# A change to a kernel

A Trainium2 kernel in Tile for eight cores. Each change is traced through the code before it is run; then its result is given, and at the end why.

## The inputs

From the reference program:

~~~python
D_MODEL = 1024
BATCH = 1
SEQ = 1024
DEPTH = 1
D_MIX = D_MODEL
D_SSM = D_MIX // 2
SSM_GROUP = 16
N_SSM_GROUPS = D_SSM // SSM_GROUP
SSM_STATE = 64
N_DIR = 2
D_FOURIER = D_MIX - D_SSM
N_FOURIER_HEADS = 4
FOURIER_HEAD_DIM = D_FOURIER // N_FOURIER_HEADS
D_FF = 2816
CONV_WIDTH = 3
RMS_EPS = 1e-6
DT_MIN = 1e-3
DT_MAX = 1e-1
kernel_name = "hymba_style_s5_fnet_convffn_encoder"
_drawn_inputs = setup_float32
def setup_float32(seed: int = 0) -> dict:
    key = jax.random.key(0)
    ks = jax.random.split(key, 24)
    f32 = jnp.float32
    G, P, H = N_SSM_GROUPS, SSM_STATE, SSM_GROUP
    def nrm(k, shape, scale):
        return jax.random.normal(k, shape, f32) * scale
    x = jax.random.normal(ks[0], (BATCH, SEQ, D_MODEL), f32)
    g_mix = 1.0 + nrm(ks[1], (DEPTH, D_MODEL), 0.02)
    w_in = nrm(ks[2], (DEPTH, D_MODEL, D_MIX), D_MODEL ** -0.5)
    ssm_lam_re = -0.5 * jnp.exp(nrm(ks[3], (DEPTH, N_DIR, G, P), 0.05))
    n_idx = jnp.arange(P, dtype=f32)
    ssm_lam_im = math.pi * n_idx + nrm(ks[4], (DEPTH, N_DIR, G, P), 0.01)
    ssm_log_dt = jax.random.uniform(ks[5], (DEPTH, N_DIR, G), f32,
                                    math.log(DT_MIN), math.log(DT_MAX))
    b_scale = (2.0 * H) ** -0.5
    ssm_b_re = nrm(ks[6], (DEPTH, N_DIR, G, P, H), b_scale)
    ssm_b_im = nrm(ks[7], (DEPTH, N_DIR, G, P, H), b_scale)
    c_scale = P ** -0.5
    ssm_c_re = nrm(ks[8], (DEPTH, N_DIR, G, H, P), c_scale)
    ssm_c_im = nrm(ks[9], (DEPTH, N_DIR, G, H, P), c_scale)
    ssm_d = nrm(ks[10], (DEPTH, D_SSM), 1.0)
    w_glu = nrm(ks[11], (DEPTH, D_SSM, D_SSM), D_SSM ** -0.5)
    b_glu = nrm(ks[12], (DEPTH, D_SSM), 0.02)
    w_fourier = nrm(ks[13], (DEPTH, N_FOURIER_HEADS, FOURIER_HEAD_DIM, FOURIER_HEAD_DIM),
                    FOURIER_HEAD_DIM ** -0.5)
    w_out = nrm(ks[14], (DEPTH, D_MIX, D_MODEL), D_MIX ** -0.5)
    g_ffn = 1.0 + nrm(ks[15], (DEPTH, D_MODEL), 0.02)
    w_up = nrm(ks[16], (DEPTH, D_MODEL, 2 * D_FF), D_MODEL ** -0.5)
    conv_w = nrm(ks[17], (DEPTH, CONV_WIDTH, 2 * D_FF), CONV_WIDTH ** -0.5)
    conv_b = nrm(ks[18], (DEPTH, 2 * D_FF), 0.02)
    w_down = nrm(ks[19], (DEPTH, D_FF, D_MODEL), D_FF ** -0.5)
    g_final = 1.0 + nrm(ks[20], (D_MODEL,), 0.02)
    return {
        "x": x, "g_mix": g_mix, "w_in": w_in,
        "ssm_lam_re": ssm_lam_re, "ssm_lam_im": ssm_lam_im, "ssm_log_dt": ssm_log_dt,
        "ssm_b_re": ssm_b_re, "ssm_b_im": ssm_b_im, "ssm_c_re": ssm_c_re, "ssm_c_im": ssm_c_im,
        "ssm_d": ssm_d, "w_glu": w_glu, "b_glu": b_glu, "w_fourier": w_fourier,
        "w_out": w_out, "g_ffn": g_ffn, "w_up": w_up, "conv_w": conv_w, "conv_b": conv_b,
        "w_down": w_down, "g_final": g_final,
    }
def setup_float32(seed=0):
    import zlib
    import numpy as np
    out = dict(_drawn_inputs(seed))
    spreads = {}
    factors = {'g_mix': 4.707,
     'ssm_lam_re': 8.0,
     'b_glu': 8.0,
     'g_ffn': 4.033,
     'conv_b': 4.046,
     'g_final': 2.95}
    for name, (base, spread) in spreads.items():
        noise = np.random.default_rng([zlib.crc32(name.encode()), seed]).standard_normal(out[name].shape)
        drawn = base * np.exp(spread * noise) if base else spread * noise
        out[name] = __import__('jax').numpy.asarray(drawn.astype(out[name].dtype))
    for name, factor in factors.items():
        out[name] = (out[name] * factor).astype(out[name].dtype)
    return out
def setup_inputs():
    return {k: jnp.asarray(v).astype(jnp.bfloat16) for k, v in setup_float32(0).items()}
~~~

## The kernel

This version passes the check below. Parts that the changes do not touch are left out, as marked.

~~~python
import contextlib
import math
import ml_dtypes
import numpy as np
import concourse.bass as bass
from concourse import mybir
from concourse.libnrt import get_dma_mask_from_physical
from concourse.replica_groups import PhysicalAddress, logical_to_physical_core_id
AF = mybir.ActivationFunctionType
ALU = mybir.AluOpType
BF = mybir.dt.bfloat16
F32 = mybir.dt.float32
ALL = ("core_a", "core_b", "hbm")
GROUPS = [list(range(8))]
TWO_PI = 2.0 * math.pi
NFF = 11
UPG = ((0, 2), (2, 5), (5, 7), (7, 9), (9, 11))
NOWN = 4
NEARLY = 2
EPS = 1e-6
MAGIC = 12582912.0
TURN = 2.0 * math.pi * (1 - 1e-6)
C_ID, C_CC, C_SC, C_IOTA = 0, 128, 256, 384
C_END = 512
NK = 257
def input_shard_spec():
    return {
        "ssm_lam_re": (None, None, ALL, None),
        "ssm_lam_im": (None, None, ALL, None),
        "ssm_log_dt": (None, None, ALL),
        "ssm_b_re": (None, None, ALL, None, None),
        "ssm_b_im": (None, None, ALL, None, None),
        "ssm_c_re": (None, None, ALL, None, None),
        "ssm_c_im": (None, None, ALL, None, None),
        "ssm_d": (None, ALL),
    }
# ... lines 37 to 53 left out
def _route(arm, rank):
    base = arm.logical - arm.logical % 8
    dst = logical_to_physical_core_id(base + rank)
    return PhysicalAddress.from_phys(dst), get_dma_mask_from_physical(arm.pa.phys, dst)
def kernel(tc, ins, outs):
    nc = tc.nc
    V, S, G, T = nc.vector, nc.scalar, nc.gpsimd, nc.tensor
    out = outs[0]
    c_np, cs_np, ed_np = _constants()
    cst_d = nc.inline_tensor(c_np, "cst")
# ... lines 64 to 67 left out
    with tc.sbuf_pool(name="wp", bufs=1) as wp, tc.psum_pool(name="ps", bufs=8) as pp:
        def ps(shape, dt=F32):
            return pp.tile(shape, dt, tag="b", name="b")
        sp = wp
        def sb(shape, dt, name, pool=None):
            return (pool or sp).tile(shape, dt, name=name, tag=name)
# ... lines 74 to 76 left out
        cst = sb([128, C_END], BF, "cst_sb", wp)
        gfin = sb([128, 1024], BF, "gfin", wp)
# ... lines 79 to 92 left out
        hg = sb([128, 8, 130], BF, "hg", wp)
        hn = sb([128, 8, 130], BF, "hn", wp)
        hp = sb([128, 8, 130], BF, "hp", wp)
        sq = sb([128, 8, 130], BF, "sq", wp)
        mhalf = sb([128, 8], F32, "mhalf", wp)
        dum = sb([128, 2], F32, "dum", wp)
        epst = sb([128, 1], F32, "epst", wp)
        ident = cst[:, C_ID : C_ID + 128]
        with tc.sbuf_pool(name="fp", bufs=1) as fp:
            sp = fp
            ET = mybir.EngineType
# ... lines 104 to 113 left out
            def load_in(e, k, c):
                e.dma_start(out=wv[k // 4][:] if c else win[:, k : k + 4, :], in_=w_in[:, k : k + 4, c : c + 512])
# ... lines 116 to 121 left out
            S.activation(dum[:, 0:1], dum[:, 1:2], AF.Exp)
            nc.sync.dma_start(out=cst[:], in_=cst_d[:, :])
            nc.sync.dma_start(
                out=pst[0:4, :].rearrange("g (d p) -> g d p", d=2),
                in_=ins["ssm_lam_re"][0].rearrange("d g p -> g d p"),
            )
            wf = sb([128, 4, 128], BF, "wf")
            gmx = sb([128, 8], BF, "gmx")
            pg = sb([8, 128], BF, "pg")
# ... lines 131 to 134 left out
            for ri, nm in enumerate(("ssm_b_re", "ssm_b_im")):
                for d in range(2):
# ... lines 137 to 139 left out
                    )
            nc.sync.dma_start(out=wf[:], in_=ins["w_fourier"][0].rearrange("g p c -> p g c"))
            cstg = sb([64, 2, 2, 64], BF, "cstg")
            for ri, nm in enumerate(("ssm_c_re", "ssm_c_im")):
# ... lines 144 to 150 left out
            rep16 = sb([16, 8, 16], BF, "rep16")
            dcol = sb([128, 4], F32, "dcol")
            G.dma_start(out=dc1[:], in_=ins["ssm_d"][0].rearrange("(g h) -> h g", h=16))
            dk = sb([128, 4, 128], BF, "dk")
            cs = sb([128, 8, 2 * NK], BF, "cs")
            vB = sb([128, 128], BF, "vB")
# ... lines 157 to 176 left out
            def load_small(n):
                for _ in range(n):
                    o, i = small.pop(0)
                    nc.sync.dma_start(out=o, in_=i)
            wu = ins["w_up"][0].rearrange("(k p) (b s c) -> s p b k c", p=128, b=2, s=2)
            wd = ins["w_down"][0].rearrange("(s t p) c -> s t p c", s=2, p=128)
            def load_up(n, q):
                a, b = UPG[n]
                nc.sync.dma_start(
                    out=wup[n][:, q],
                    in_=wu[bass.ds(half, 1), :, q, :, 128 * a : 128 * b].rearrange("s p k c -> (s p) k c"),
                )
# ... lines 189 to 198 left out
            CW = [sb([128, 4, 17, 16], BF, f"CW{r}") for r in range(2)]
# ... lines 200 to 202 left out
            NQ = 9
# ... lines 204 to 208 left out
            sndv = sb([128, 8, 128], BF, "sndv")
            G.tensor_copy(rep16[:], cst[0:16, C_ID : C_ID + 16].unsqueeze(1).to_broadcast([16, 8, 16]))
            w_ps = ps([128, 128])
            def keep_warm(n):
                for _ in range(n):
                    T.matmul(w_ps[:], ones[:], ones[:], start=True, stop=True)
            keep_warm(38)
            V.tensor_copy(
                pst[64:68, :].rearrange("g (d p) -> g d p", d=2),
                ld4[64:68, :].unsqueeze(2).to_broadcast([4, 2, 64]),
            )
            pps = ps([128, 128], BF)
            T.transpose(pps[:], pst[:], ident)
            keep_warm(6)
            pg_ps = ps([128, 8], BF)
            T.transpose(pg_ps[:], pg[:], cst[0:8, C_ID : C_ID + 8])
            xt_ps = [ps([128, 4, 128], BF) for _ in range(2)]
            for k in range(8):
                T.transpose(xt_ps[k // 4][:, k % 4, :], xown[:, 128 * k : 128 * k + 128], ident)
            prm = sb([128, 3, 4], F32, "prm")
            V.tensor_copy(prm[:], pps[:, 0:96].rearrange("p (k c) -> p k c", k=3)[:, :, 0:4])
            dc_ps = ps([128, 4])
            T.matmul(dc_ps[:], rep16[:].rearrange("a b c -> a (b c)"), dc1[:], start=True, stop=True)
            xT = [sb([128, 4, 128], BF, f"xT{h}") for h in range(2)]
            dt = sb([128, 4], F32, "dt")
# ... lines 234 to 240 left out
            V.tensor_add(den[:], lsq[:, 0], lsq[:, 1])
            qio = cst[:, C_IOTA : C_IOTA + NQ].unsqueeze(2).to_broadcast([128, NQ, 4])
            aq = sb([128, NQ, 4], F32, "aq")
            V.tensor_scalar_mul(ab[:, 1, :], ab[:, 1, :], 1.0 / TWO_PI)
# ... lines 245 to 260 left out
            V.tensor_mul(li[:], lam, den[:].unsqueeze(1).to_broadcast([128, 2, 4]))
            V.tensor_scalar(rd[:], th[:], MAGIC, MAGIC, ALU.add, ALU.subtract)
            V.tensor_sub(th[:], th[:], rd[:])
            S.activation(sc[:], th[:], AF.Sin, scale=TURN)
            rot = sb([128, 2, 4, 128], F32, "rot")
            kk = sb([128, 4, 128], F32, "kk")
            cio = cst[:, C_IOTA : C_IOTA + 128].unsqueeze(1).to_broadcast([128, 4, 128])
            rdec = sb([128, 4, 128], F32, "rdec")
            G.tensor_scalar_mul(hid[:], ident, 0.5)
            G.tensor_copy(rdec[:], eq[:, 8, :].unsqueeze(2).to_broadcast([128, 4, 128]))
            G.memset(rdec[:, :, 0:1], 0.0)
            G.tensor_scalar(rinv[:], ss[:], 1.0 / 1024, EPS, ALU.mult, ALU.add)
            G.tensor_tensor(rinv[:], rinv[:], mhalf[:, 0:1], ALU.pow)
            G.tensor_mul(rot[:, 1], cio, th[:, 1, 8, :].unsqueeze(2).to_broadcast([128, 4, 128]))
            V.tensor_scalar(kk[:], rot[:, 1], MAGIC, MAGIC, ALU.add, ALU.subtract)
            pw = sb([128, 2, NQ, 4], F32, "pw")
            V.tensor_mul(pw[:], sc[:], eq[:].unsqueeze(1).to_broadcast([128, 2, NQ, 4]))
            CO = [sb([128, 4, 8, 16], BF, f"CO{r}") for r in range(2)]
            SQ = [128, 4, NQ, 16]
            m1c = sb([128, 2, 4, 144], BF, "m1c")
            m2c = sb([128, 2, 4, 144], BF, "m2c")
            def bc_c(ri):
                return cc[:, ri].unsqueeze(2).to_broadcast(SQ)
            def bc_q(ri):
                return pw[:, ri].rearrange("p q g -> p g q").unsqueeze(3).to_broadcast(SQ)
            def v9(m):
                return m.rearrange("p g (j h) -> p g j h", h=16)
            nn = sb([128, 2, 4], F32, "nn")
            V.tensor_scalar_add(nn[:, 0], pw[:, 0, 1], -1.0)
            V.tensor_copy(nn[:, 1], pw[:, 1, 1])
            pwb = sb([128, 2, 8, 4], F32, "pwb")
            V.tensor_copy(pwb[0:64], pw[0:64, :, 7::-1, :])
            V.tensor_copy(pwb[64:128], pw[64:128, :, 0:8, :])
            q1 = sb([128, 2, 4], F32, "q1")
            q2 = sb([128, 2, 4], F32, "q2")
            V.tensor_mul(q1[:], nn[:], li[:, 0].unsqueeze(1).to_broadcast([128, 2, 4]))
            V.tensor_mul(q2[:], nn[:], li[:, 1].unsqueeze(1).to_broadcast([128, 2, 4]))
            qq = sb([128, 2, 4], F32, "qq")
            V.tensor_add(qq[:, 0], q1[:, 0], q2[:, 1])
            V.tensor_sub(qq[:, 1], q1[:, 1], q2[:, 0])
            b1 = sb([128, 2, 4, 16], F32, "b1")
            b2 = sb([128, 2, 4, 16], F32, "b2")
            BSH = [128, 2, 4, 16]
            V.tensor_mul(b1[:], bst[:], qq[:, 0].unsqueeze(2).unsqueeze(1).to_broadcast(BSH))
            V.tensor_mul(b2[:], bst[:], qq[:, 1].unsqueeze(2).unsqueeze(1).to_broadcast(BSH))
            bb = sb([128, 2, 4, 16], F32, "bb")
            V.tensor_sub(bb[:, 0], b1[:, 0], b2[:, 1])
            V.tensor_add(bb[:, 1], b1[:, 1], b2[:, 0])
            keep_warm(3)
            u0_ps = ps([128, 512])
            for k in range(8):
                T.matmul(u0_ps[:], xT[k // 4][:, k % 4, :], win[:, k, :], start=k == 0, stop=k == 7)
            c_ps = ps([128, 2, 64], BF)
            for ri in range(2):
                T.transpose(
                    c_ps[:, ri, :], cstg[:, ri].rearrange("q d p -> q (d p)"), cst[0:64, C_ID : C_ID + 64]
                )
            cc = sb([128, 2, 4, 16], F32, "cc")
            S.activation(sndu[:].rearrange("t s f -> t (s f)"), u0_ps[:], AF.Identity, scale=rinv[:])
            S.copy(wv[1][0:1, 0, 0:1], sndu[0:1, 0, 0:1])
            S.copy(cc[:].rearrange("p r g h -> p r (g h)"), c_ps[:])
            load_in(nc.sync, 4, 512)
            nc.sync.dma_start(out=cs[:], in_=cs_d[:, :, :])
# ... lines 324 to 326 left out
            with tc.collective(replica_groups=GROUPS, shared_outs=[utok[:], pq[:]], sems=2) as a2a:
                def exchange(n, dst, src):
                    inc = a2a.remote_dma_broadcast_einops(
                        dst[:], src[:], remote_sem=a2a.sems[n], rearrange="R (P Q) S F -> S (R P) Q F",
                        sizes={"Q": 8},
                    )
                    a2a.wait_inc(a2a.sems[n], inc, acquire=[dst[:]])
                exchange(0, utok, sndu)
                tc.no_sync_barrier()
                man = tc.manual_schedule(engines={ET.PE, ET.DVE, ET.Activation, ET.Pool, ET.SP})
                man.__enter__()
                S.copy(dcol[:], dc_ps[:])
                for g in range(4):
                    S.activation(dk[:, g, :], ident, AF.Copy, scale=dcol[:, g : g + 1])
                G.tensor_sub(rot[:, 1], rot[:, 1], kk[:])
                S.copy(bbp[:, 0, :, 112:128], bb[:, 0])
                S.mul(bbp[:, 1, :, 112:128], bb[:, 1], -1.0)
                rt = sb([128, 2, 4, 128], BF, "rt")
                S.activation(rt[:, 1], rot[:, 1], AF.Sin, scale=TURN)
                S.activation(rot[:, 0], rot[:, 1], AF.Abs)
                S.activation(rt[:, 0], rot[:, 0], AF.Sin, scale=-TURN, bias=hpi[:])
                BL = [sb([128, 4, 128], BF, f"BL{r}") for r in range(2)]
                m1 = [sb([128, 4, 128], BF, f"m1{r}") for r in range(2)]
                m2 = [sb([128, 4, 128], BF, f"m2{r}") for r in range(2)]
                SH = [128, 4, 8, 16]
                def bc_b(ri):
                    return bb[:, ri].unsqueeze(2).to_broadcast(SH)
                def bc_p(ri):
                    return pwb[:, ri].rearrange("p j g -> p g j").unsqueeze(3).to_broadcast(SH)
                def v4(m):
                    return m[:].rearrange("p g (j h) -> p g j h", h=16)
                G.tensor_mul(v4(m2[1]), bc_b(1), bc_p(0))
                V.tensor_mul(v4(m1[0]), bc_b(0), bc_p(0))
                V.tensor_mul(v4(m2[0]), bc_b(1), bc_p(1))
                V.tensor_sub(BL[0][:], m1[0][:], m2[0][:])
                utg = sb([128, 4, 8, 16], BF, "utg")
                V.tensor_copy(utg[:], utok[:].rearrange("c j (g h) -> c g j h", h=16))
                V.tensor_mul(v4(m1[1]), bc_b(0), bc_p(1))
                V.tensor_add(BL[1][:], m1[1][:], m2[1][:])
                ab_ps = [ps([128, 4, 2, 64]) for _ in range(2)]
                AB = sb([128, 4, 2, 2, 64], BF, "AB")
                for n, c in ((0, C_CC), (1, C_SC)):
                    T.matmul(
                        ab_ps[n][:].rearrange("p g s c -> p (g s c)"), cst[:, c : c + 128],
                        wf[:].rearrange("p g c -> p (g c)"), start=True, stop=True,
                    )
                vt_ps = ps([128, 4, 128])
                def project_v(h):
                    for k in range(4):
                        for g in range(4):
                            T.matmul(
                                vt_ps[:, g, :], wv[h][:, k, 128 * g : 128 * g + 128], xT[h][:, k, :],
                                start=h == 0 and k == 0 and g == 0, stop=h == 1 and k == 3, skip_group_check=True,
                            )
                project_v(0)
                bt_ps = [ps([128, 4, 128], BF) for _ in range(2)]
                BT = [sb([128, 4, 128], BF, f"BT{r}") for r in range(2)]
                u_ps = ps([128, 4, 128], BF)
                U = sb([128, 4, 128], BF, "U")
                for g in range(4):
                    T.transpose(bt_ps[0][:, g, :], BL[0][:, g, :], ident)
                S.copy(BT[0][:], bt_ps[0][:])
                for g in range(4):
                    T.transpose(u_ps[:, g, :], utg[:, g].rearrange("c j h -> c (j h)"), ident)
                V.tensor_copy(U[:], u_ps[:])
                for g in range(4):
                    T.transpose(bt_ps[1][:, g, :], BL[1][:, g, :], ident)
                S.copy(BT[1][:], bt_ps[1][:])
                G.tensor_mul(v9(m2c[:, 0]), bc_c(1), bc_q(1))
                G.tensor_mul(v9(m2c[:, 1]), bc_c(1), bc_q(0))
                V.tensor_mul(v9(m1c[:, 0]), bc_c(0), bc_q(0))
                V.tensor_mul(v9(m1c[:, 1]), bc_c(0), bc_q(1))
                e_ps = [ps([128, 4, 128]) for _ in range(2)]
                E = [sb([128, 4, 128], BF, f"E{r}") for r in range(2)]
                for ri in range(2):
                    for g in range(4):
                        T.matmul(e_ps[ri][0:64, g, :], BT[ri][:, g, 0:64], U[:, g, :], start=True, stop=True)
                        T.matmul(e_ps[ri][64:128, g, :], BT[ri][:, g, 64:128], U[:, g, ::-1], start=True, stop=True)
                    S.copy(E[ri][:], e_ps[ri][:])
                def taps(e, ri):
                    o = ALU.add if ri else ALU.subtract
                    e.tensor_tensor(CW[ri][0:64, :, 8:17, :], v9(m1c[:, ri])[0:64], v9(m2c[:, ri])[0:64], o)
                    e.tensor_tensor(CW[ri][64:128, :, 8::-1, :], v9(m1c[:, ri])[64:128], v9(m2c[:, ri])[64:128], o)
                def taps_out(e, ri):
                    e(CO[ri][0:64], CW[ri][0:64, :, 9:17, :])
                    e(CO[ri][64:128], CW[ri][64:128, :, 0:8, :])
                taps(G, 1)
                taps_out(G.tensor_copy, 1)
                cosT, sinT = rt[:, 0], rt[:, 1]
                t1 = [sb([128, 4, 128], BF, f"t1{i}") for i in range(4)]
                zin = [sb([128, 4, 128], BF, f"zin{r}") for r in range(2)]
                Z = [sb([128, 4, 128], BF, f"Z{r}") for r in range(2)]
                def scan(ri):
                    V.tensor_tensor_scan(
                        Z[ri][:].rearrange("p g c -> p (g c)"),
                        rdec[:].rearrange("p g c -> p (g c)"),
                        zin[ri][:].rearrange("p g c -> p (g c)"),
                        0.0,
                        ALU.mult,
                        ALU.add,
                    )
                V.tensor_mul(t1[0][:], E[0][:], cosT)
                V.tensor_mul(t1[2][:], E[0][:], sinT)
                V.tensor_mul(t1[1][:], E[1][:], sinT)
                V.tensor_mul(t1[3][:], E[1][:], cosT)
                V.tensor_add(zin[0][:], t1[0][:], t1[1][:])
                V.tensor_sub(zin[1][:], t1[2][:], t1[3][:])
                scan(0)
                taps(V, 0)
                for n in range(2):
                    S.copy(AB[:, :, :, n, :], ab_ps[n][:])
                project_v(1)
                vT = sb([128, 4, 128], BF, "vT")
                S.copy(vT[:], vt_ps[:])
                v_ps = [ps([128, 4, 128]) for _ in range(2)]
                for g in range(4):
                    T.matmul(
                        v_ps[g // 2][:, 2 * (g % 2) : 2 * (g % 2) + 2, :], vT[:, g, :],
                        AB[:, g].rearrange("p s n c -> p (s n c)"), start=g % 2 == 0, stop=g % 2 == 1,
                        skip_group_check=True,
                    )
                for n in range(2):
                    S.activation(sndv[:, 4 * n : 4 * n + 4, :], v_ps[n][:], AF.Identity, scale=rinv[:])
                k_ps = ps([128, 4, 128])
                def kernel(ri):
                    for j in range(8):
                        a = 7 - j
                        for g in range(4):
                            T.matmul(
                                k_ps[:, g, :], bbp[:, ri, g, 16 * a : 16 * a + 128],
                                CW[ri][:, g, 1 + a : 9 + a, :].rearrange("p q h -> p (q h)"),
                                start=False, stop=ri == 0 and j == 7, skip_group_check=True,
                            )
                for g in range(4):
                    T.matmul(k_ps[:, g, :], ident, dk[:, g, :], start=g == 0, stop=False, skip_group_check=True)
                kernel(1)
                wo = ins["w_out"][0].rearrange("(h p k) c -> h p k c", h=2, k=4)
                S.copy(wout[0:1, 4, 0:1], sndv[0:1, 4, 0:1])
                for h in (1, 0):
                    nc.sync.dma_start(out=wout[:, 4 * h : 4 * h + 4], in_=wo[h])
                    load_small(4 if h else len(small))
                S.activation(dum[:, 0:1], rt[:, 0, 0, 0:1], AF.Gelu_apprx_tanh)
                man.__exit__(None, None, None)
# ... lines 470 to 477 left out
            X = [sb([128, 4, 128], BF, f"X{r}") for r in range(2)]
            for ri in range(2):
                S.copy(X[ri][0:64, :, 0:1], zero[0:64, :].unsqueeze(2))
                S.copy(X[ri][64:128, :, 127:128], zero[64:128, :].unsqueeze(2))
            def chunk_state(e, ri, d):
                a, b = w1[2 * ri], w1[2 * ri + 1]
                o = ALU.subtract if ri else ALU.add
                if d == 0:
                    e.tensor_tensor(X[ri][0:64, :, 1:128], a[0:64, :, 0:127], b[0:64, :, 0:127], o)
                else:
                    e.tensor_tensor(X[ri][64:128, :, 0:127], a[64:128, :, 126::-1], b[64:128, :, 126::-1], o)
            V.tensor_mul(w1[1][:], Z[1][:], sinT)
            chunk_state(G, 0, 1)
            V.tensor_mul(w1[2][:], Z[1][:], cosT)
            chunk_state(V, 0, 0)
            chunk_state(V, 1, 0)
            chunk_state(V, 1, 1)
            kernel(0)
            KM = sb([128, 4, 128], BF, "KM")
            S.copy(KM[:], k_ps[:])
            taps_out(S.copy, 0)
            quarter = [[ps([64, NK]) for _ in range(2)] for _ in range(2)]
            def fourier(n, odd):
                for j in range(odd, 8, 2):
                    T.matmul(
                        quarter[n][odd][:], pq[:, j, 64 * n : 64 * n + 64], cs[:, j, NK * n : NK * n + NK],
                        start=j == odd, stop=j == odd + 6,
                    )
            fourier(0, 0)
            fourier(0, 1)
            fourier(1, 0)
            y_ps = ps([128, 4, 128])
            for g in range(4):
                T.matmul(
                    y_ps[:, g, :], U[:, g, :], KM[:, g, :], start=g == 0, stop=False, skip_group_check=True
                )
            for ri in range(2):
                for g in range(4):
                    T.matmul(
                        y_ps[:, g, :], X[ri][:, g, :], CO[ri][:, g].rearrange("p j h -> p (j h)"),
                        start=False, stop=ri == 1, skip_group_check=True,
                    )
            fourier(1, 1)
            fsd = [sb([64, 2, NK], BF, f"fsd{n}") for n in range(2)]
            fod = [sb([64, NK], BF, f"fod{n}") for n in range(2)]
            def combine(n):
                S.copy(fod[n][:], quarter[n][1][:])
                V.tensor_add(fsd[n][:, 0, :], quarter[n][0][:], fod[n][:])
                V.tensor_sub(fsd[n][:, 1, :], quarter[n][0][:], fod[n][:])
            combine(0)
            Zt = hn[:].rearrange("p a b -> p (a b)")[:, 0:512].rearrange("p (j g h) -> p j g h", j=8, g=4)
            S.activation(
                Zt.rearrange("c j g h -> c g j h"),
                y_ps[:].rearrange("c g (j h) -> c g j h", h=16),
                AF.Gelu_apprx_tanh,
            )
            z_ps = [ps([64, 4, 128]) for _ in range(2)]
            for j in (0, 7, 1, 2, 3, 4, 5, 6):
                T.matmul(
                    z_ps[j // 4][:, j % 4, :], Zt[:, j].rearrange("c g h -> c (g h)"), hid[:], start=True, stop=True
                )
            zo = zz[:, :, 1:129].rearrange("p r (c j) -> p r c j", j=8)
            S.copy(zz[:, 1:8, 0:1], z_ps[1][:, 3, 15:127:16].unsqueeze(2))
            S.copy(zz[:, 0:7, 129:130], z_ps[0][:, 0, 16:128:16].unsqueeze(2))
            V.tensor_copy(zo[:, :, :, 0:4], z_ps[0][:].rearrange("p j (r c) -> p r c j", c=16))
            S.copy(zo[:, :, :, 4:8], z_ps[1][:].rearrange("p j (r c) -> p r c j", c=16))
            combine(1)
            S.mul(bgh[:], bgl[:], 0.5)
            fy = yf[:].rearrange("p (h b r) i -> p h b r i", h=2, b=2)
            for h in range(2):
                V.tensor_sub(
                    fy[:, h, 0, :, 1:129], fsd[0][:, h, 0:256].rearrange("p (r i) -> p r i", i=128),
                    fsd[1][:, h, 0:256].rearrange("p (r i) -> p r i", i=128),
                )
                V.tensor_add(
                    fy[:, 1 - h, 1, :, 1:129], fsd[0][:, h, 256:0:-1].rearrange("p (r i) -> p r i", i=128),
                    fsd[1][:, h, 256:0:-1].rearrange("p (r i) -> p r i", i=128),
                )
            V.tensor_copy(yf[:, 1:8, 0:1], yf[:, 0:7, 128:129])
            V.tensor_copy(yf[:, 0:7, 129:130], yf[:, 1:8, 1:2])
            V.tensor_copy(wup[0][0:1, 0, 0, 0:1], yf[0:1, 0, 1:2])
            for n in range(2):
                for q in range(2):
                    load_up(n, q)
            man.__exit__(None, None, None)
            tc.no_sync_barrier()
            vps = ps([128, 96], BF)
            T.transpose(vps[:], vB[0:96, :], cst[0:96, C_ID : C_ID + 96])
            V.tensor_copy(vec[:], vps[:])
            with tc.collective(replica_groups=GROUPS, shared_outs=[fP[:], zP[:]], sems=2) as cc:
                for n, (dst, src) in enumerate(((zP, zz), (fP, yf))):
                    inc = cc.remote_dma_broadcast_einops(
                        dst[:], src[:], remote_sem=cc.sems[n], rearrange="R (P Q) S F -> S (R P) Q F",
                        sizes={"Q": 4},
                    )
                    cc.wait_inc(cc.sems[n], inc.ins.remote_sem_inc() if hasattr(inc, "ins") else inc, acquire=[dst[:]])
        with tc.sbuf_pool(name="lp", bufs=1, reuse_waits="tile") as lp:
            wdn = []
            def load_dn(t):
                nc.sync.dma_start(out=wdn[t][:], in_=wd[bass.ds(half, 1), t].rearrange("s p c -> (s p) c"))
            for t in range(NFF):
                wdn.append(sb([128, 1024], BF, f"wdn{t}", lp))
            load_dn(0)
            gal = sb([128, 8, 513], F32, "gal", lp)
            man = tc.manual_schedule(engines={ET.PE, ET.Activation, ET.DVE})
            man.__enter__()
            hb = [ps([128, 3, 130]) for _ in range(3)]
            def hps(m):
                return hb[m // 3][:, m % 3, :]
            for m in range(8):
                T.matmul(
                    hps(m), xh[:, 128 * m : 128 * m + 128], hsel[:], start=m % 3 == 0, stop=False,
                    skip_group_check=True,
                )
                T.matmul(
                    hps(m)[:, 1:129], xown[:, 128 * m : 128 * m + 128], ident, start=False, stop=False,
                    skip_group_check=True,
                )
            w2_ps = ps([128, 512])
            def keep_warm2(n):
                for _ in range(n):
                    T.matmul(w2_ps[:, 0:128], ones[:], ones[:], start=True, stop=True)
            def up_mm(o, i, b, src):
                n = next(n for n, g in enumerate(UPG) if i < g[1])
                w = 128 * (i - UPG[n][0])
                for k in range(8):
                    T.matmul(o, wup[n][:, b, k, w : w + 128], src[:, k, :], start=k == 0, stop=k == 7)
            for m in range(4):
                g_ps = ps([128, 130])
                for k in range(4):
                    T.matmul(g_ps[:], wglu[:, k, m:512:4], zP[:, k, :], start=k == 0, stop=k == 3)
                S.activation(gt[:, m, :], g_ps[:], AF.Tanh, bias=bgh[:, m : m + 1], scale=1.0)
                V.scalar_tensor_tensor(zg[:, m], gt[:, m], 1.0, zP[:, m], ALU.add, ALU.mult)
            for k in range(4):
                for m in range(8):
                    T.matmul(
                        hps(m), wout[:, 4 + k, 128 * m : 128 * m + 128], fP[:, k, :], start=False, stop=False,
                        skip_group_check=True,
                    )
            S.activation(dum[:, 0:1], gt[:, 3, 0:1], AF.Sqrt, scale=0.0)
            s_ps = ps([128, 130])
            def sums(b):
                for m in range(3 * b, min(3 * b + 3, 8)):
                    T.matmul(s_ps[:], ones[:], sq[:, m, :], start=m == 0, stop=m == 7)
            for b in range(3):
                m0, m1 = 3 * b, min(3 * b + 3, 8)
                for k in range(4):
                    for m in range(m0, m1):
                        T.matmul(
                            hps(m), wout[:, k, 128 * m : 128 * m + 128], zg[:, k, :], start=False, stop=k == 3,
                            skip_group_check=True,
                        )
                S.activation(sq[:, m0:m1, :], hb[b][:, 0 : m1 - m0, :], AF.Square)
# ... lines 631 to 637 left out
            for i in range(NEARLY):
                u_p = ps([128, 2, 130])
                for b in range(2):
                    up_mm(u_p[:, b, :], i, b, hg)
                early.append(u_p)
            rbf = sb([128, 130], F32, "rbf", wp)
            rbs = sb([128, 130], BF, "rbs", wp)
            S.activation(rbf[:], s_ps[:], AF.Sqrt, bias=epst[:], scale=1.0 / 1024)
            with nc.allow_low_precision("row scales enter the normalised tokens in bf16"):
                V.reciprocal(rbs[:], rbf[:])
            S.activation(dum[:, 0:1], rbf[:, 0:1], AF.Gelu_apprx_tanh)
            for q in range(4):
                V.tensor_mul(
                    hn[:, 2 * q : 2 * q + 2, :], hg[:, 2 * q : 2 * q + 2, :],
                    rbs[:].unsqueeze(1).to_broadcast([128, 2, 130]),
                )
            V.tensor_copy(wdn[1][0:1, 0:1], hn[0:1, 7, 0:1])
            for b in range(3):
                m0, m1 = 3 * b, min(3 * b + 3, 8)
                S.copy(hT[:, m0:m1, :], hb[b][:, 0 : m1 - m0, :])
            man.__exit__(None, None, None)
            dn = iter(range(1, NFF))
            load_dn(next(dn))
            for n in range(2, len(UPG)):
                for q in range(2):
                    load_up(n, q)
                for _ in range(2):
                    load_dn(next(dn))
            for t in dn:
                load_dn(t)
            nc.sync.dma_start(out=gfin[:], in_=ins["g_final"].rearrange("(o d) -> o d", o=1).to_broadcast([128, 1024]))
            def to_peer(cc, dst, src):
                for arm in tc.SwitchCoreId([mybir.EngineType.Pool], n=128):
                    pa, mask = _route(arm, (arm.logical % 8) ^ 1)
                    cc.remote_dma(
                        dst, src, remote_sem=cc.sems[0], pid=pa.pnc, routing_id=pa.rid, dma_engine_mask=mask
                    )
                cc.wait_inc(cc.sems[0], 16, acquire=[dst])
            with tc.collective(
                replica_groups=GROUPS, shared_outs=[hp[:]], sems=1, alternate_barrier_sems=True
            ) as cc:
                to_peer(cc, hp[:], hn[:])
            man = tc.manual_schedule(engines={ET.PE})
            man.__enter__()
            op = lp
            oa = ps([128, 512])
            o_ps = [ps([128, 512]) for _ in range(2)]
            def residual(o, h, a, b):
                for m in range(a, b):
                    T.matmul(
                        o[:, 128 * (m - a) : 128 * (m - a) + 128], hT[:, m, 1:129], ident,
                        start=m == a, stop=False, skip_group_check=True,
                    )
            ps_out = sb([128, 1024], BF, "ps_out", lp)
            ps_in = sb([128, 1024], BF, "ps_in", lp)
            def up(i, src, own, defer=False):
                us = []
                for b in range(2):
                    if own and i < NEARLY:
                        u = op.tile([128, 130], F32, tag="us", name="us", bufs=4)
                        V.tensor_mul(u[:], early[i][:, b, :], rbs[:])
                    else:
                        u = ps([128, 130])
                        up_mm(u[:], i, b, src)
                    us.append(u)
                cv = [op.tile([128, 128], F32, tag=f"cv{b}", name=f"cv{b}", bufs=3) for b in range(2)]
                ga = op.tile([128, 128], F32, tag="ga", name="ga", bufs=3)
                if own:
                    hh = op.tile([128, 128], BF, name=f"ho{i}")
                else:
                    hh = op.tile([128, 128], BF, tag="hh", name="hh", bufs=5)
                for b in range(2):
                    t = i + 11 * b
                    S.activation(
                        cv[b][:], us[b][:, 1:129], AF.Identity,
                        bias=vec[:, 66 + t : 67 + t], scale=vec[:, 22 + t : 23 + t],
                    )
                for c, o in ((0, 0), (2, 44)):
                    for b in range(2):
                        t = i + 11 * b + o
                        V.scalar_tensor_tensor(
                            cv[b][:], us[b][:, c : c + 128], vec[:, t : t + 1], cv[b][:], ALU.mult, ALU.add
                        )
                def fin():
                    S.activation(ga[:], cv[0][:], AF.Gelu_apprx_tanh)
                    (G if i < NOWN or NOWN + 1 < i < NFF - 1 and own else V).tensor_mul(hh[:], ga[:], cv[1][:])
                if defer:
                    return hh, fin
                fin()
                return hh
            def down(hh, i, o, a, b, first=False, last=False):
                T.matmul(o[:], hh[:], wdn[i][:, a:b], start=first, stop=last, skip_group_check=True)
            ho, hq = {}, {}
            def down_a(i, last=False):
                down(ho[i], i, oa, 0, 512, last=last)
            def down_peer(i):
                for h in range(2):
                    down(hq[i], i, o_ps[h], 512 * h, 512 * h + 512, i == 0, i == NFF - 1)
            for i in range(NOWN):
                ho[i] = up(i, hn, True)
            for i in range(NFF):
                hq[i] = up(i, hp, False)
                if i == 0:
# ... lines 741 to 745 left out
            for i in range(2):
                ho[NOWN + i] = up(NOWN + i, hn, True)
                for j in ((NFF - 3,), (NFF - 2, NFF - 1))[i]:
                    down_peer(j)
            S.copy(ps_out[:, 0:512], o_ps[0][:])
            V.tensor_copy(ps_out[:, 512:1024], o_ps[1][:])
            man.__exit__(None, None, None)
            with tc.collective(
                replica_groups=GROUPS, shared_outs=[ps_in[:]], sems=1, alternate_barrier_sems=True
            ) as cc:
                to_peer(cc, ps_in[:], ps_out[:])
            man = tc.manual_schedule(engines={ET.PE, ET.Activation, ET.DVE})
            man.__enter__()
            fin = None
            for i in range(NOWN + 2, NFF):
                ho[i], nxt = up(i, hn, True, defer=True)
                if fin:
                    fin()
                fin = nxt
                down_a(i - 2)
            fin()
            S.activation(dum[:, 0:1], ho[NFF - 1][:, 0:1], AF.Sqrt, scale=0.0)
            og0 = op.tile([128, 256], F32, name="og0")
            ogc = op.tile([128, 128], F32, name="ogc")
            ogd = op.tile([128, 129], F32, name="ogd")
            fs = op.tile([128, 3], F32, name="fs")
            ms = op.tile([128, 2], F32, name="ms")
            jf = op.tile([128, 512], BF, name="jf")
            oc, od = ps([128, 256]), ps([128, 256])
            def add_peer(o, a, b):
                T.matmul(o[:], ident, ps_in[:, a:b], start=False, stop=False, skip_group_check=True)
            def half(o, n, a, b, dst):
                S.activation(jf[:, 0 : b - a], o[:], AF.Square, scale=1.0 / 32, accum_out=fs[:, n : n + 1])
                V.tensor_mul(dst.bitcast(BF), o[:], gfin[:, a:b])
            def down_c(a, b, last=False):
                for i in range(a, b):
                    down(ho[i], i, oc, 512, 768, last=last)
            def down_d(a, b, last=False):
                for i in range(a, b):
                    down(ho[i], i, od, 768, 1024, last=last)
# ... lines 786 to 788 left out
            add_peer(oa, 0, 512)
            down_a(NFF - 2)
            down_a(NFF - 1, True)
            half(oa, 0, 0, 512, og0[:])
            down_c(4, NFF - 1)
            add_peer(oc, 512, 768)
            down_c(NFF - 1, NFF, True)
            half(oc, 1, 512, 768, ogc[:])
            V.scalar_tensor_tensor(ms[:, 0:1], fs[:, 0:1], EPS, fs[:, 1:2], ALU.add, ALU.add)
            add_peer(od, 768, 1024)
            down_d(0, NFF - 1)
            down_d(NFF - 1, NFF, True)
            half(od, 2, 768, 1024, ogd[:, 0:128])
            fr = ogd[:, 128:129]
# ... lines 803 to 805 left out
            with tc.collective(
                replica_groups=GROUPS, shared_outs=[gal[:]], sems=7, alternate_barrier_sems=True
            ) as cc:
                for arm in tc.SwitchCoreId([ET.Pool, ET.SP, ET.DVE], n=128):
# ... lines 810 to 818 left out
                    else:
                        cc.wait_entry_barrier(synchronizes=[gal[:]])
                        for q in range(8):
                            row = op.tile([128, 1024], BF, name=f"row{q}")
# ... lines 823 to 833 left out
~~~

## The check

Each version is built for the chip and then run in the instruction-level simulator with its race detector on. The run must end, and the outputs must be finite and agree with the reference within bounds. A version can fail by a data race, a semaphore race, a deadlock, NaN or inf, wrong values, a read of memory that it has not written, or a refusal by the build. The simulator fills memory that was never written with NaN and refuses most reads of bytes that still belong to an earlier tile. Tile gives a tile its slot at its first write; tiles of one tag take their slots in the order in which the code first writes them, while other ready work may be reordered; a deadlock over slots is found when the kernel is built.

## Change 1, to the kernel above

~~~diff
--- before.py
+++ after.py
@@ -272,7 +272,6 @@
             G.tensor_scalar(rinv[:], ss[:], 1.0 / 1024, EPS, ALU.mult, ALU.add)
             G.tensor_tensor(rinv[:], rinv[:], mhalf[:, 0:1], ALU.pow)
             G.tensor_mul(rot[:, 1], cio, th[:, 1, 8, :].unsqueeze(2).to_broadcast([128, 4, 128]))
-            V.tensor_scalar(kk[:], rot[:, 1], MAGIC, MAGIC, ALU.add, ALU.subtract)
             pw = sb([128, 2, NQ, 4], F32, "pw")
             V.tensor_mul(pw[:], sc[:], eq[:].unsqueeze(1).to_broadcast([128, 2, NQ, 4]))
             CO = [sb([128, 4, 8, 16], BF, f"CO{r}") for r in range(2)]
@@ -298,6 +297,7 @@
             qq = sb([128, 2, 4], F32, "qq")
             V.tensor_add(qq[:, 0], q1[:, 0], q2[:, 1])
             V.tensor_sub(qq[:, 1], q1[:, 1], q2[:, 0])
+            V.tensor_scalar(kk[:], rot[:, 1], MAGIC, MAGIC, ALU.add, ALU.subtract)
             b1 = sb([128, 2, 4, 16], F32, "b1")
             b2 = sb([128, 2, 4, 16], F32, "b2")
             BSH = [128, 2, 4, 16]
@@ -336,8 +336,15 @@
                 man = tc.manual_schedule(engines={ET.PE, ET.DVE, ET.Activation, ET.Pool, ET.SP})
                 man.__enter__()
                 S.copy(dcol[:], dc_ps[:])
-                for g in range(4):
-                    S.activation(dk[:, g, :], ident, AF.Copy, scale=dcol[:, g : g + 1])
+                ab_ps = [ps([128, 4, 2, 64]) for _ in range(2)]
+                AB = sb([128, 4, 2, 2, 64], BF, "AB")
+                for n, c in ((0, C_CC), (1, C_SC)):
+                    T.matmul(
+                        ab_ps[n][:].rearrange("p g s c -> p (g s c)"), cst[:, c : c + 128],
+                        wf[:].rearrange("p g c -> p (g c)"), start=True, stop=True,
+                    )
+                    S.copy(AB[:, :, :, n, :], ab_ps[n][:])
+                keep_warm(6)
                 G.tensor_sub(rot[:, 1], rot[:, 1], kk[:])
                 S.copy(bbp[:, 0, :, 112:128], bb[:, 0])
                 S.mul(bbp[:, 1, :, 112:128], bb[:, 1], -1.0)
@@ -363,13 +370,6 @@
                 V.tensor_copy(utg[:], utok[:].rearrange("c j (g h) -> c g j h", h=16))
                 V.tensor_mul(v4(m1[1]), bc_b(0), bc_p(1))
                 V.tensor_add(BL[1][:], m1[1][:], m2[1][:])
-                ab_ps = [ps([128, 4, 2, 64]) for _ in range(2)]
-                AB = sb([128, 4, 2, 2, 64], BF, "AB")
-                for n, c in ((0, C_CC), (1, C_SC)):
-                    T.matmul(
-                        ab_ps[n][:].rearrange("p g s c -> p (g s c)"), cst[:, c : c + 128],
-                        wf[:].rearrange("p g c -> p (g c)"), start=True, stop=True,
-                    )
                 vt_ps = ps([128, 4, 128])
                 def project_v(h):
                     for k in range(4):
@@ -411,7 +411,6 @@
                     e(CO[ri][0:64], CW[ri][0:64, :, 9:17, :])
                     e(CO[ri][64:128], CW[ri][64:128, :, 0:8, :])
                 taps(G, 1)
-                taps_out(G.tensor_copy, 1)
                 cosT, sinT = rt[:, 0], rt[:, 1]
                 t1 = [sb([128, 4, 128], BF, f"t1{i}") for i in range(4)]
                 zin = [sb([128, 4, 128], BF, f"zin{r}") for r in range(2)]
@@ -433,11 +432,12 @@
                 V.tensor_sub(zin[1][:], t1[2][:], t1[3][:])
                 scan(0)
                 taps(V, 0)
-                for n in range(2):
-                    S.copy(AB[:, :, :, n, :], ab_ps[n][:])
                 project_v(1)
                 vT = sb([128, 4, 128], BF, "vT")
-                S.copy(vT[:], vt_ps[:])
+                for g in range(4):
+                    if g == 2:
+                        S.copy(vT[:], vt_ps[:])
+                        S.activation(dk[:, g, :], ident, AF.Copy, scale=dcol[:, g : g + 1])
                 v_ps = [ps([128, 4, 128]) for _ in range(2)]
                 for g in range(4):
                     T.matmul(
@@ -492,6 +492,7 @@
             chunk_state(V, 0, 0)
             chunk_state(V, 1, 0)
             chunk_state(V, 1, 1)
+            taps_out(S.copy, 1)
             kernel(0)
             KM = sb([128, 4, 128], BF, "KM")
             S.copy(KM[:], k_ps[:])
@@ -556,7 +557,7 @@
             V.tensor_copy(yf[:, 1:8, 0:1], yf[:, 0:7, 128:129])
             V.tensor_copy(yf[:, 0:7, 129:130], yf[:, 1:8, 1:2])
             V.tensor_copy(wup[0][0:1, 0, 0, 0:1], yf[0:1, 0, 1:2])
-            for n in range(2):
+            for n in range(3):
                 for q in range(2):
                     load_up(n, q)
             man.__exit__(None, None, None)
@@ -577,7 +578,6 @@
                 nc.sync.dma_start(out=wdn[t][:], in_=wd[bass.ds(half, 1), t].rearrange("s p c -> (s p) c"))
             for t in range(NFF):
                 wdn.append(sb([128, 1024], BF, f"wdn{t}", lp))
-            load_dn(0)
             gal = sb([128, 8, 513], F32, "gal", lp)
             man = tc.manual_schedule(engines={ET.PE, ET.Activation, ET.DVE})
             man.__enter__()
@@ -651,17 +651,19 @@
                     hn[:, 2 * q : 2 * q + 2, :], hg[:, 2 * q : 2 * q + 2, :],
                     rbs[:].unsqueeze(1).to_broadcast([128, 2, 130]),
                 )
-            V.tensor_copy(wdn[1][0:1, 0:1], hn[0:1, 7, 0:1])
+            V.tensor_copy(gfin[0:1, 0:1], hn[0:1, 7, 0:1])
+            V.tensor_copy(wdn[0][0:1, 0:1], hn[0:1, 7, 0:1])
             for b in range(3):
                 m0, m1 = 3 * b, min(3 * b + 3, 8)
                 S.copy(hT[:, m0:m1, :], hb[b][:, 0 : m1 - m0, :])
             man.__exit__(None, None, None)
-            dn = iter(range(1, NFF))
+            dn = iter(range(NFF))
             load_dn(next(dn))
-            for n in range(2, len(UPG)):
+            load_dn(next(dn))
+            for n in range(3, len(UPG)):
                 for q in range(2):
                     load_up(n, q)
-                for _ in range(2):
+                for _ in range(3):
                     load_dn(next(dn))
             for t in dn:
                 load_dn(t)
~~~

### Trace

1. Hunks, in order.
 - (a) `V.tensor_scalar(kk[:], rot[:, 1], ...)` moves from after the `rot[:, 1]` product to after `qq`.
 - (b) The four-trip `dk` loop after `S.copy(dcol[:], dc_ps[:])` is removed. In its place come `ab_ps`, `AB`, the two DFT matmuls, the two `S.copy(AB...)`, and `keep_warm(6)` on `w_ps`.
 - (c) The old `ab_ps`/`AB` block is removed.
 - (d) `taps_out(G.tensor_copy, 1)` is removed.
 - (e) The old `AB` copies go. `S.copy(vT[:], vt_ps[:])` and a `dk` activation now stand in a `for g in range(4)` loop under `if g == 2:`.
 - (f) `taps_out(S.copy, 1)` appears before `kernel(0)`.
 - (g) `load_up` runs for n in 0..2 in the first phase instead of 0..1.
 - (h) The early `load_dn(0)` is removed.
 - (i) The one-element write goes to `gfin` and `wdn[0]` instead of `wdn[1]`; the load order changes to `iter(range(NFF))`.

2. Hunk (a). `kk` is read by `G.tensor_sub(rot[:, 1], rot[:, 1], kk[:])`. Does any reader or a rewrite of `rot[:, 1]` come between? The printed lines between the old and new positions touch `pw`, `nn`, `pwb`, `q1`, `q2`, `qq` only. The subtract on Pool still follows in the code, so Tile records Pool after Vector. The same values are computed.

3. Hunk (b), PSUM slots. Tag "b" has 8 slots of one bank. Tiles first written in printed order: `w_ps`, `pps`, `pg_ps`, `xt_ps[0]`, `xt_ps[1]`, `dc_ps`, `u0_ps`, `c_ps`, eight tiles. Then `ab_ps[0]` and `ab_ps[1]` are the ninth and tenth. `w_ps` now stays live until `keep_warm(6)`, which PE issues after the `ab_ps` matmuls. Could `ab_ps[0]` wait for the slot of `w_ps` and close a cycle on PE? Slots come from the free pool, and `pps` is done after `V.tensor_copy(prm[:], ...)` with any other reader in code before this point. `dc_ps` is done with `S.copy(dcol[:], dc_ps[:])`; `u0_ps` and `c_ps` are done with the `sndu` and `cc` evacuations. None of these depends on the new `keep_warm(6)`. At least four slots are free, so two tiles find room without `w_ps`.

4. Hunk (b), operands and data. Each matmul writes `[128, 4, 2, 64]` fp32, 512 columns, exactly one bank, with `start=True`. It reads `cst` and `wf`, both DMA loaded in printed lines before it. The Scalar copies read `ab_ps[n]` whole and write `AB[:, :, :, n, :]`; n = 0 and 1 cover all of `AB`. The bank of `ab_ps[0]` differs from that of `ab_ps[1]`, so the copy of one beside the matmul of the other does not collide. Hunk (c) removes the old definitions; the later reader `AB[:, g]` in the `v_ps` matmuls uses the same Python name, bound earlier in the same block.

5. Slots after that. `ab_ps` used to be held until the late copies; now it is free early. Later tiles are `vt_ps`, `bt_ps` x2, `u_ps`, `e_ps` x2, `v_ps` x2, `k_ps`. Held banks are fewer than before once `keep_warm(6)` has run, since the two `ab_ps` banks return sooner. In the Scalar stream the two AB copies wait on PE matmuls whose inputs are constants and weights, so Scalar is not blocked on anything behind it.

6. Hunk (d) with (f). `CO[1]` was written by Pool right after `taps(G, 1)`; now Scalar writes it before `kernel(0)`. First reader: the `y_ps` matmuls with `CO[ri]`, after `fourier(1, 0)` in code. `taps_out(e, ri)` calls `e(CO[ri][0:64], CW[ri][0:64, :, 9:17, :])`, and `S.copy(out, in)` takes exactly these two arguments, as `taps_out(S.copy, 0)` already shows. `CW[1]` is complete from `taps(G, 1)`: partitions 0-63 fill 8..16 and partitions 64-127 fill 0..8, which covers the ranges 9..16 and 0..7 that are read. Nothing printed rewrites `CW[1]`. Both halves of `CO[1]` are written before the read.

7. Hunk (e), run by hand. The loop is
 `for g in range(4):` / `if g == 2:` / `S.copy(vT[:], vt_ps[:])` / `S.activation(dk[:, g, :], ident, AF.Copy, scale=dcol[:, g : g + 1])`.
 The activation has the same indent as the copy, inside the `if`. Trip g = 0: nothing. Trip g = 1: nothing. Trip g = 2: `vT` copied once in full, and `dk[:, 2, :]` written. Trip g = 3: nothing. So `vT` is complete, but only one of four 128-column slices of `dk` is written.

8. Does anything else write `dk[:, 0]`, `dk[:, 1]`, `dk[:, 3]`? `dk = sb([128, 4, 128], BF, "dk")` only names the tile. The earlier four-trip loop was the printed writer, and hunk (b) deletes it. A memset in lines 157 to 176 is unseen; the passing code wrote every slice and needed none.

9. The reader: `for g in range(4): T.matmul(k_ps[:, g, :], ident, dk[:, g, :], start=g == 0, stop=False, ...)`. Trip 0 already takes `dk[:, 0, :]` as the moving operand, unwritten. `dk` is in pool `fp`, `bufs=1`, own tag, so the slot gets its place at the write of slice 2, and the other 768 bytes per partition were written by no one. The simulator holds NaN there. The chain goes on: `k_ps` to `KM` to `y_ps` to `Zt`, then all of the output. Slices 0, 1 and 3 have no writer for the reads to race with, so no race is reported; only the contents are missing.

10. Hunk (g). `wup[2]` gets its two `load_up(2, q)` DMAs earlier; its reads come later in `up` for i of 5 and 6. In the later loop `range(3, len(UPG))` gives n = 3, 4, so every n from 0 to 4 is loaded once.

11. Hunks (h), (i). `dn` yields 0 and 1, then three per n for n = 3, 4 (2..7), then 8, 9, 10 in the last loop: all 11 `wdn` tiles once. `gfin[0:1, 0:1]` and `wdn[0][0:1, 0:1]` are bf16 Vector writes followed in code by DMAs covering the same bytes; Tile orders the overlap. The copies read `hn[0:1, 7, 0:1]`, written by the last `hn` trip just above. `wdn[1]` is no longer pre-written, and its first write is its DMA.

12. Weighing. Every hunk but (e) closes. The loop in (e) leaves slices 0, 1 and 3 of `dk` unwritten on every schedule, and the `k_ps` matmul reads slice 0 first. That read of never-written memory comes first. The forecast is a failure by a read of memory never written, with NaN as the near alternative name for the same event.

Verdict before the run: it reads memory that it has not written, or goes out of bounds (chance of passing: 3 in 100).

### Result

The version read memory that it had not written, or went out of bounds.

~~~text
concourse.bass_interp.WorkerFailure: Worker process crashed during simulation: 1 (exit code 1), 2 (exit code 1), 3 (exit code 1), 4 (exit code 1), 6 (exit code 1), 7 (exit code 1), 8 (exit code 1)
Worker 1 raised RuntimeError: Attempt to read data for sbuf tensor dk_173 (id: 50) accessed memory that's uninitialized
(The other workers' errors are in this exception's `raised`, and on stderr.)
~~~

## Trying a fix

Steps 7 to 9 of the trace found this fault: the message's uninitialized sbuf tensor dk_173, raised by worker 1, is `dk`, whose activation fell under `if g == 2:`. A repair must write all four slices before the `k_ps` matmuls while the `vT` copy keeps its single place.

~~~diff
--- before.py
+++ after.py
@@ -438,5 +438,5 @@
                     if g == 2:
                         S.copy(vT[:], vt_ps[:])
-                        S.activation(dk[:, g, :], ident, AF.Copy, scale=dcol[:, g : g + 1])
+                    S.activation(dk[:, g, :], ident, AF.Copy, scale=dcol[:, g : g + 1])
                 v_ps = [ps([128, 4, 128]) for _ in range(2)]
                 for g in range(4):
~~~

With the activation outside the `if`, trips 0 to 3 write all four slices of `dk`, and `vT` is still copied once, after two of them. Both precede their readers, and `dcol` is complete. No tile, bank or semaphore is added. The remaining risk is a second fault hidden behind the first: the earlier `keep_warm(6)` with its hold on `w_ps`, the moved loads, or left-out lines that touch `gfin` or `wdn`. These traced clean, so a pass is likely. Chance of passing: 88 in 100.

The patched version passed the check.

The run bears out the cause, and the patch cures the fault. It moves one line out of the `if`, adds no wait beyond what the new writes need, and gives up no part of the change. `vT` is still copied once. No other printed place needs mending. The other hunks passed together and were not tested one by one, and the patched version was not run on a chip.

## Why change 1 failed

The deciding rule is the check's own: a version can fail by a read of memory that it has not written, here a matmul's operand, and naming a tile with `sb(...)` writes nothing. Before the change, a loop with no condition in it ran all four trips and protected the `k_ps` matmuls.

On a chip (not run) the harm would be real by the code: the three slices would hold whatever bytes lay there, and those would replace the `ssm_d` diagonal term in `k_ps`, then `KM` and `y_ps`, giving wrong numbers.

The trace in hindsight. The forecast was right, and steps 7 to 9 decided it. Step 5 is false in "Later tiles are `vt_ps`, `bt_ps` x2, `u_ps`, `e_ps` x2, `v_ps` x2, `k_ps`": the two `quarter` pairs, `y_ps`, `z_ps` and more also follow under tag "b". Step 2 is too narrow in "touch `pw`, `nn`, `pwb`, `q1`, `q2`, `qq` only": those lines also read `sc`, `eq` and `li`, none of which bears on `kk` or `rot[:, 1]`. Step 9's "then all of the output" was not run. Steps 3 and 8 leaned on left-out lines: other readers of `pps`, and a possible memset of `dk`. The message settles the second, as no hidden line filled what was read. The patched version's pass settles, for the simulator, the doubts over slots, the `CO[1]` move and the load order, taken together.

To carry over. When a per-slice write loop is moved, merged or put under a condition, run every trip and check that each slice a later instruction reads is still written before that read.
